# HGRN2 stage: scores of the two directions in separate PSUM banks, and a new interleaving of the per-head turn on the tensor, scalar and vector engines

A Trainium2 kernel in raw Bass, reviewed for correctness before it was run.

## The reference

~~~python
import math
import jax, jax.numpy as jnp
from jax import lax
import numpy as np
D_MODEL = 1024
BATCH = 1
SEQ = 512
DEPTH = 2
GRID_W = 64
CTX_LEN = 256
N_MIXERS = 3
RMS_EPS = 1e-6
CONV_WIDTH = 3
HGRN_HEADS = 8
HGRN_HEAD_DIM = D_MODEL // HGRN_HEADS
HGRN_CHUNK = 32
S5_GROUP = 16
S5_GROUPS = D_MODEL // S5_GROUP
S5_STATE = 64
S5_MIN_STEP = 1e-3
S5_MAX_STEP = 1e-1
S5_CLIP = 1e-4
PEER_HEADS = 8
PEER_NKEYS = 128
PEER_EXPERTS = PEER_NKEYS * PEER_NKEYS
PEER_QDIM = 256
PEER_HALF = PEER_QDIM // 2
PEER_TOPK = 16
PEER_BLOCK = 128
PEER_V_SCALE = 0.5
kernel_name = 'hybrid_conv_hgrn2_s5_peer_dit'
def _n_layers_of(kind):
    return len(range(kind, DEPTH, N_MIXERS))
def rms_norm(x, g):
    xf = x.astype(jnp.float32)
    y = xf * lax.rsqrt(jnp.mean(xf * xf, axis=-1, keepdims=True) + RMS_EPS)
    return (y * g.astype(jnp.float32)).astype(x.dtype)
def adaln(cond, w, b):
    return jnp.split(jax.nn.silu(cond) @ w + b, 6, axis=-1)
def modulate(h, shift, scale):
    return h * (1 + scale) + shift
def centred_conv3(z, k):
    pad = [(0, 0)] * (z.ndim - 2) + [(1, 1), (0, 0)]
    zp = jnp.pad(z, pad)
    return zp[..., :-2, :] * k[0] + zp[..., 1:-1, :] * k[1] + zp[..., 2:, :] * k[2]
def short_conv_mixer(h, w_in, k, w_out, rows):
    gate_b, gate_c, v = jnp.split(h @ w_in, 3, axis=-1)
    z = gate_c * v
    if rows is None:
        zc = centred_conv3(z, k)
    else:
        bn, t, ch = z.shape
        zc = centred_conv3(z.reshape(bn, rows, GRID_W, ch), k).reshape(bn, t, ch)
    return (gate_b * zc) @ w_out
def gla_chunk_scan(q, k, v, g, s0):
    bn, t, nh, dk = q.shape
    L = HGRN_CHUNK
    n = t // L
    def chunks(a):
        return a.reshape(bn, n, L, nh, a.shape[-1]).transpose(1, 0, 2, 3, 4)
    q, k, v, g = chunks(q), chunks(k), chunks(v), chunks(g)
    b = jnp.cumsum(g, axis=2)
    b_mid = b[:, :, L // 2:L // 2 + 1]
    scores = jnp.einsum('nblhk,nbmhk->nbhlm', q * jnp.exp(b - b_mid), k * jnp.exp(b_mid - b))
    tri = jnp.tril(jnp.ones((L, L), dtype=bool))
    o_intra = jnp.einsum('nbhlm,nbmhv->nblhv', jnp.where(tri, scores, 0.0), v)
    q_dec = q * jnp.exp(b)
    k_dec = k * jnp.exp(b[:, :, -1:] - b)
    decay = jnp.exp(b[:, :, -1])
    def step(s, xs):
        qd, kd, vv, dc = xs
        o = jnp.einsum('blhk,bhkv->blhv', qd, s)
        s = dc[..., None] * s + jnp.einsum('blhk,blhv->bhkv', kd, vv)
        return s, o
    s_last, o_inter = lax.scan(step, s0, (q_dec, k_dec, v, decay))
    o = (o_intra + o_inter).transpose(1, 0, 2, 3, 4).reshape(bn, t, nh, v.shape[-1])
    return o, s_last
def hgrn2_mixer(hc, hx, w_in, lb, norm_g, w_out):
    def project(h):
        bn, t, _ = h.shape
        heads = lambda a: a.astype(jnp.float32).reshape(bn, t, HGRN_HEADS, HGRN_HEAD_DIM)
        q, i, zf_fwd, zf_bwd, zg = jnp.split(h @ w_in, 5, axis=-1)
        dirs = []
        for d, zf in enumerate((zf_fwd, zf_bwd)):
            f = heads(lb[d] + (1.0 - lb[d]) * jax.nn.sigmoid(zf.astype(jnp.float32)))
            dirs.append((1.0 - f, jnp.log(f)))
        return heads(jax.nn.silu(q)), heads(i), dirs, zg
    qc, vc, dc, zgc = project(hc)
    qx, vx, dx, zgx = project(hx)
    s0 = jnp.zeros((hc.shape[0], HGRN_HEADS, HGRN_HEAD_DIM, HGRN_HEAD_DIM), jnp.float32)
    fl = lambda a: jnp.flip(a, axis=1)
    oc_f, sc_f = gla_chunk_scan(qc, dc[0][0], vc, dc[0][1], s0)
    ox_f, _ = gla_chunk_scan(qx, dx[0][0], vx, dx[0][1], sc_f)
    oc_b, sc_b = gla_chunk_scan(fl(qc), fl(dc[1][0]), fl(vc), fl(dc[1][1]), s0)
    ox_b, _ = gla_chunk_scan(fl(qx), fl(dx[1][0]), fl(vx), fl(dx[1][1]), sc_b)
    def readout(o, zg):
        bn, t = o.shape[:2]
        on = rms_norm(o, norm_g.reshape(HGRN_HEADS, HGRN_HEAD_DIM)).reshape(bn, t, D_MODEL)
        return (on.astype(zg.dtype) * jax.nn.silu(zg)) @ w_out
    return readout(oc_f + fl(oc_b), zgc), readout(ox_f + fl(ox_b), zgx)
def s5_discretise(lam_re, lam_im, log_step, b_re, b_im):
    step = jnp.exp(log_step.astype(jnp.float32))[:, None]
    lr = jnp.minimum(lam_re.astype(jnp.float32), -S5_CLIP)
    li = lam_im.astype(jnp.float32)
    ar, ai = step * lr, step * li
    mag = jnp.exp(ar)
    abar_r, abar_i = mag * jnp.cos(ai), mag * jnp.sin(ai)
    den = lr * lr + li * li
    fr = ((abar_r - 1.0) * lr + abar_i * li) / den
    fi = (abar_i * lr - (abar_r - 1.0) * li) / den
    br, bi = b_re.astype(jnp.float32), b_im.astype(jnp.float32)
    bbar_r = fr[..., None] * br - fi[..., None] * bi
    bbar_i = fr[..., None] * bi + fi[..., None] * br
    return (ar, ai), (abar_r, abar_i), (bbar_r, bbar_i)
def diag_ssm_scan(log_a, abar, bu, s0):
    bu_r, bu_i = bu
    if s0 is not None:
        s_r, s_i = s0
        bu_r = bu_r.at[:, 0].add(abar[0] * s_r - abar[1] * s_i)
        bu_i = bu_i.at[:, 0].add(abar[0] * s_i + abar[1] * s_r)
    counts = jnp.ones((1, bu_r.shape[1], 1, 1), jnp.float32)
    def combine(e1, e2):
        n1, r1, i1 = e1
        n2, r2, i2 = e2
        mag = jnp.exp(n2 * log_a[0])
        ang = n2 * log_a[1]
        pr, pi = mag * jnp.cos(ang), mag * jnp.sin(ang)
        return n1 + n2, pr * r1 - pi * i1 + r2, pr * i1 + pi * r1 + i2
    _, sr, si = lax.associative_scan(combine, (counts, bu_r, bu_i), axis=1)
    return sr, si
def s5_mixer(hc, hx, lam_re, lam_im, log_step, b_re, b_im, c_re, c_im, d_skip, w_glu):
    def groups(h):
        return h.astype(jnp.float32).reshape(h.shape[0], h.shape[1], S5_GROUPS, S5_GROUP)
    uc, ux = groups(hc), groups(hx)
    d_g = d_skip.astype(jnp.float32).reshape(S5_GROUPS, S5_GROUP)
    yc, yx = d_g * uc, d_g * ux
    for dn in range(2):
        log_a, abar, bbar = s5_discretise(lam_re[dn], lam_im[dn], log_step[dn], b_re, b_im)
        order = (lambda a: a) if dn == 0 else (lambda a: jnp.flip(a, axis=1))
        def drive(u):
            return (jnp.einsum('btgh,gph->btgp', u, bbar[0]), jnp.einsum('btgh,gph->btgp', u, bbar[1]))
        def read(s):
            return (jnp.einsum('btgp,ghp->btgh', s[0], c_re[dn].astype(jnp.float32))
                    - jnp.einsum('btgp,ghp->btgh', s[1], c_im[dn].astype(jnp.float32)))
        sc = diag_ssm_scan(log_a, abar, drive(order(uc)), None)
        sx = diag_ssm_scan(log_a, abar, drive(order(ux)), (sc[0][:, -1], sc[1][:, -1]))
        yc = yc + order(read(sc))
        yx = yx + order(read(sx))
    def glu(y, h):
        z = jax.nn.gelu(y.reshape(h.shape).astype(jnp.float32), approximate=False).astype(h.dtype)
        val, gate = jnp.split(z @ w_glu, 2, axis=-1)
        return val * jax.nn.sigmoid(gate)
    return glu(yc, hc), glu(yx, hx)
def peer_ffn(h, w_q, keys, u_tab, v_tab):
    bn, t, _ = h.shape
    q = (h @ w_q).astype(jnp.float32).reshape(bn, t, PEER_HEADS, 2, PEER_HALF)
    s = jnp.einsum('bthcd,hckd->bthck', q, keys.astype(jnp.float32))
    s_top, i_top = lax.top_k(s, PEER_TOPK)
    cand_s = (s_top[..., 0, :, None] + s_top[..., 1, None, :]).reshape(bn, t, PEER_HEADS, PEER_TOPK * PEER_TOPK)
    cand_i = (i_top[..., 0, :, None] * PEER_NKEYS + i_top[..., 1, None, :]).reshape(bn, t, PEER_HEADS, PEER_TOPK * PEER_TOPK)
    best_s, pos = lax.top_k(cand_s, PEER_TOPK)
    idx = jnp.take_along_axis(cand_i, pos, axis=-1)
    gates = jax.nn.softmax(best_s, axis=-1)
    n_blocks = bn * t // PEER_BLOCK
    n_sel = PEER_HEADS * PEER_TOPK
    hb = h.reshape(n_blocks, PEER_BLOCK, D_MODEL)
    ib = idx.reshape(n_blocks, PEER_BLOCK, n_sel)
    gb = gates.astype(h.dtype).reshape(n_blocks, PEER_BLOCK, n_sel)
    def experts(args):
        hh, ii, gg = args
        pre = jnp.einsum('ced,cd->ce', jnp.take(u_tab, ii, axis=0), hh)
        act = jax.nn.gelu(pre.astype(jnp.float32), approximate=False).astype(hh.dtype)
        return jnp.einsum('ce,ced->cd', act * gg, jnp.take(v_tab, ii, axis=0))
    return lax.map(experts, (hb, ib, gb)).reshape(bn, t, D_MODEL)
def setup_inputs(seed: int = 0) -> dict:
    key = jax.random.key(seed)
    ks = iter(jax.random.split(key, 40))
    nrm = lambda shape, scale: scale * jax.random.normal(next(ks), shape, jnp.float32)
    n_a, n_b, n_c = (_n_layers_of(kk) for kk in range(N_MIXERS))
    D = D_MODEL
    inv = D ** -0.5
    G, P, GC = S5_GROUPS, S5_STATE, S5_GROUP
    lam_im0 = math.pi * jnp.arange(P, dtype=jnp.float32)
    return {
        'x': nrm((BATCH, SEQ, D), 1.0),
        'c': nrm((BATCH, D), 1.0),
        'ctx': nrm((BATCH, CTX_LEN, D), 1.0),
        'c_ctx': nrm((D,), 1.0),
        'ada_w': nrm((DEPTH, D, 6 * D), 0.5 * inv),
        'ada_b': nrm((DEPTH, 6 * D), 0.02),
        'norm1_g': 1.0 + nrm((DEPTH, D), 0.02),
        'norm2_g': 1.0 + nrm((DEPTH, D), 0.02),
        'conv_w_in': nrm((n_a, D, 3 * D), inv),
        'conv_k': nrm((n_a, CONV_WIDTH, D), CONV_WIDTH ** -0.5),
        'conv_w_out': nrm((n_a, D, D), inv),
        'hgrn_w_in': nrm((n_b, D, 5 * D), inv),
        'hgrn_lb': nrm((DEPTH, 2, D), 0.1),
        'hgrn_norm_g': 1.0 + nrm((n_b, D), 0.02),
        'hgrn_w_out': nrm((n_b, D, D), inv),
        's5_lambda_re': -0.5 + nrm((n_c, 2, G, P), 0.01),
        's5_lambda_im': lam_im0 + nrm((n_c, 2, G, P), 0.01),
        's5_log_step': jax.random.uniform(next(ks), (n_c, 2, G), jnp.float32, math.log(S5_MIN_STEP), math.log(S5_MAX_STEP)),
        's5_b_re': nrm((n_c, G, P, GC), (2 * GC) ** -0.5),
        's5_b_im': nrm((n_c, G, P, GC), (2 * GC) ** -0.5),
        's5_c_re': nrm((n_c, 2, G, GC, P), (2 * P) ** -0.5),
        's5_c_im': nrm((n_c, 2, G, GC, P), (2 * P) ** -0.5),
        's5_d': nrm((n_c, D), 1.0),
        's5_w_glu': nrm((n_c, D, 2 * D), inv),
        'peer_w_q': nrm((DEPTH, D, PEER_HEADS * PEER_QDIM), inv),
        'peer_keys': nrm((DEPTH, PEER_HEADS, 2, PEER_NKEYS, PEER_HALF), PEER_HALF ** -0.5),
        'peer_u': nrm((DEPTH, PEER_EXPERTS, D), inv),
        'peer_v': nrm((DEPTH, PEER_EXPERTS, D), PEER_V_SCALE),
        'final_g': 1.0 + nrm((D,), 0.02),
    }
def reference(x, c, ctx, c_ctx, ada_w, ada_b, norm1_g, norm2_g, conv_w_in, conv_k, conv_w_out,
              hgrn_w_in, hgrn_lb, hgrn_norm_g, hgrn_w_out, s5_lambda_re, s5_lambda_im, s5_log_step,
              s5_b_re, s5_b_im, s5_c_re, s5_c_im, s5_d, s5_w_glu, peer_w_q, peer_keys, peer_u, peer_v,
              final_g):
    rows = x.shape[1] // GRID_W
    lb_soft = jax.nn.softmax(hgrn_lb.astype(jnp.float32), axis=0)
    lower_bounds = jnp.cumsum(lb_soft, axis=0) - lb_soft[0]
    xc = ctx
    for i in range(DEPTH):
        kind, j = i % N_MIXERS, i // N_MIXERS
        last = i == DEPTH - 1
        mx = [m[:, None, :] for m in adaln(c, ada_w[i], ada_b[i])]
        mc = adaln(c_ctx, ada_w[i], ada_b[i]) if (not last or kind != 0) else None
        hx = modulate(rms_norm(x, norm1_g[i]), mx[0], mx[1])
        if kind == 0:
            yx = short_conv_mixer(hx, conv_w_in[j], conv_k[j], conv_w_out[j], rows)
            yc = None if last else short_conv_mixer(modulate(rms_norm(xc, norm1_g[i]), mc[0], mc[1]),
                                                     conv_w_in[j], conv_k[j], conv_w_out[j], None)
        else:
            hc = modulate(rms_norm(xc, norm1_g[i]), mc[0], mc[1])
            if kind == 1:
                yc, yx = hgrn2_mixer(hc, hx, hgrn_w_in[j], lower_bounds[i], hgrn_norm_g[j], hgrn_w_out[j])
            else:
                yc, yx = s5_mixer(hc, hx, s5_lambda_re[j], s5_lambda_im[j], s5_log_step[j], s5_b_re[j],
                                  s5_b_im[j], s5_c_re[j], s5_c_im[j], s5_d[j], s5_w_glu[j])
        x = x + mx[2] * yx
        x = x + mx[5] * peer_ffn(modulate(rms_norm(x, norm2_g[i]), mx[3], mx[4]),
                                 peer_w_q[i], peer_keys[i], peer_u[i], peer_v[i])
        if not last:
            xc = xc + mc[2] * yc
            xc = xc + mc[5] * peer_ffn(modulate(rms_norm(xc, norm2_g[i]), mc[3], mc[4]),
                                       peer_w_q[i], peer_keys[i], peer_u[i], peer_v[i])
    return rms_norm(x, final_g)
_drawn_inputs = setup_inputs
def setup_inputs(seed=0):
    import zlib
    import numpy as np
    out = dict(_drawn_inputs(seed))
    spreads = {}
    factors = {'ctx': 8.0,
     'c_ctx': 8.0,
     'norm1_g': 2.881,
     'norm2_g': 26.456,
     'hgrn_lb': 8.0,
     'hgrn_norm_g': 42.514,
     'final_g': 2.717}
    for name, (base, spread) in spreads.items():
        noise = np.random.default_rng([zlib.crc32(name.encode()), seed]).standard_normal(out[name].shape)
        drawn = base * np.exp(spread * noise) if base else spread * noise
        out[name] = __import__('jax').numpy.asarray(drawn.astype(out[name].dtype))
    for name, factor in factors.items():
        out[name] = (out[name] * factor).astype(out[name].dtype)
    return out
~~~

## The kernel before

This version passed the check below.

Parts that the change does not touch are left out, as marked.

~~~python
from contextlib import ExitStack
import concourse.bass as bass
from concourse import mybir
from concourse.alu_op_type import AluOpType as ALU
ACT = mybir.ActivationFunctionType
AX = mybir.AxisListType
F32 = mybir.dt.float32
F32R = mybir.dt.float32r
BF16 = mybir.dt.bfloat16
U32 = mybir.dt.uint32
P = 128
D = 1024
KC = D // P
SEQ, CTX = 512, 256
TOK = SEQ + CTX
GRID_W = 64
HEADS = 8
TOPK = 16
NKEYS = 128
LISTS = 2 * HEADS
CHUNK = 32
XCH = SEQ // CHUNK
CCH = CTX // CHUNK
NCH = XCH + CCH
EPS = 1e-6
LOWEST = -3.0e38
RAW = 4
SPLIT = 2
STAGE_T = 32
QUAD = 4
GROUPS = NKEYS // QUAD
SPARSE = (2, 1)
LEAD = (16, 20)
UBUF = 4
VBUF = (8, 4)
def banks(tokens):
    return [(t0, min(512, tokens - t0)) for t0 in range(0, tokens, 512)]
class Trunk:
    def __init__(self, nc, ctx, a):
        self.nc, self.a = nc, a
        def sb(name, shape, dt=F32):
            return ctx.enter_context(nc.sbuf_tensor(name, shape, dt))
        def sem(name):
            return ctx.enter_context(nc.semaphore(name))
# ... lines 45 to 61 left out
        self.psum = ctx.enter_context(nc.psum_tensor("psum", [P, 8, 512], F32))
# ... lines 63 to 74 left out
    def sem(self, name):
        self.own.append(self.own_ctx.enter_context(self.nc.semaphore(name)))
# ... lines 77 to 91 left out
    def load(self, sp, src, i, slot, n_raw, turn):
        sp.wait_ge(self.lo_done, i + (self.tiles + RAW - n_raw + 1))
        sp.dma_start(self.raw[:, slot, :], src).then_inc(self.raw_in[slot], 16)
    def hi(self, act, i, slot, s, turn):
        act.wait_ge(self.raw_in[slot], turn * 16 + (self.raw_at[slot] + 16))
        act.wait_ge(self.tile_done, i + (self.tiles + 1 - len(self.more)))
        act.activation(self.weights(s)[0], self.raw[:, slot, :], ACT.Copy).then_inc(self.hi_done, 1)
    def hi_of_next(self, act, i, slot, s, turn):
# ... lines 100 to 102 left out
    def lo(self, pool, i, slot, s):
        pool.wait_ge(self.hi_done, i + (self.tiles + 1))
        hi, lo = self.weights(s)
        pool.tensor_tensor(lo, self.raw[:, slot, :], hi.bitcast(F32), ALU.subtract).then_inc(self.lo_done, 1)
    def context_h(self, scope, tag):
        self.hc_hi = scope.enter_context(self.nc.sbuf_tensor("hc_hi" + tag, [P, KC, CTX], F32R))
        self.hc_lo = scope.enter_context(self.nc.sbuf_tensor("hc_lo" + tag, [P, KC, CTX], F32R))
    def moving(self, tokens):
        x = [(self.h_hi[:, :, 0:min(tokens, SEQ)], self.h_lo[:, :, 0:min(tokens, SEQ)])]
        return x + ([(self.hc_hi[:], self.hc_lo[:])] if tokens == TOK else [])
    def product(self, pe, i, s, moving, ks=range(KC), w=None):
        if ks[0] == 0:
            pe.wait_ge(self.lo_done, i + (self.tiles + RAW + 1))
# ... lines 116 to 141 left out
def stage_front(t, nxt):
    nc, a = t.nc, t.a
    with ExitStack() as ctx:
        sb = lambda n, s, d=F32: ctx.enter_context(nc.sbuf_tensor(n, s, d))
# ... lines 146 to 153 left out
        SLOTS = 3
# ... lines 155 to 168 left out
        N = 6 * D // 512
        FIRST = 4
# ... lines 171 to 173 left out
        with nc.Block() as block:
            @block.sync
            def _(sp):
# ... lines 177 to 188 left out
                for x in range(RAW):
                    sp.dma_start(t.raw[:, x, :], nxt(x)).then_inc(t.raw_in[x], 16)
            @block.gpsimd
            def _(pool):
# ... lines 193 to 195 left out
                pool.iota(t.iota[:], pattern=[[1, P]], base=0, channel_multiplier=0,
                          allow_small_or_imprecise_dtypes=True).then_inc(const_done, 1)
                pool.wait_ge(id_zero, 1)
                pool.affine_select(out=t.ident[:], in_=t.ident[:], compare_op=ALU.not_equal, fill=1.0,
# ... lines 200 to 242 left out
            def _(pe):
                def rows(n):
                    pe.wait_ge(aw_in[n % SLOTS], 16 * (n // SLOTS + 1))
                    if n >= 2:
# ... lines 247 to 336 left out
def stage_norm(t, layer, n, tokens):
# ... lines 338 to 342 left out
    with ExitStack() as ctx:
        sb = lambda nm, s, d=F32: ctx.enter_context(nc.sbuf_tensor(nm + tag, s, d))
# ... lines 345 to 423 left out
def stage_conv(t, y_hi, y_lo, nxt):
    nc = t.nc
    T = TOK
    n = 3 * KC
    BODY = 12
    ADA_SLOTS = 6
    ADA = 48 * BODY // n
    with ExitStack() as ctx:
        sb = lambda nm, s, d=F32: ctx.enter_context(nc.sbuf_tensor(nm, s, d))
# ... lines 433 to 447 left out
        STEPS = 5
        with nc.Block() as block:
# ... lines 450 to 470 left out
            def _(act):
                def load(i):
                    t.load(act, t.a["conv_w_in"][i] if i < n else nxt(i - n), i, i % RAW, RAW, None)
                def evac(i):
                    c = i // 3
                    if i % 3 == 0:
# ... lines 477 to 493 left out
            def _(dve):
# ... lines 495 to 507 left out
                with dve.Fori(0, n // BODY) as q:
                    for m in range(BODY // 3):
# ... lines 510 to 519 left out
                        kk = kern[:, bass.ds(c, 1), :].rearrange("p a n -> p (a n)")
                        dve.tensor_scalar(zc[:], z[:], kk[:, 1:2], None, ALU.mult).then_inc(conv_step, 1)
                        s = 1
                        for tap in (0, 2):
# ... lines 524 to 555 left out
def stage_mix_out(t, layer, w_name, tokens, moving, nxt, ready=RAW, y=None):
    nc = t.nc
    segs = [(0, SEQ, 0)] + ([(SEQ, CTX, 1)] if tokens == TOK else [])
    with ExitStack() as ctx:
        tmp = ctx.enter_context(nc.sbuf_tensor(f"mix{layer}", [P, 2, tokens], F32))
        copied, added = t.sem(f"mix_copied{layer}"), t.sem(f"mix_added{layer}")
        y_hi_done, y_lo_done = t.sem(f"y_hi_done{layer}"), t.sem(f"y_lo_done{layer}")
        with nc.Block() as block:
# ... lines 564 to 581 left out
            def _(act):
                def evac(i):
                    t.wait_product(act, i)
                    if i >= 2:
# ... lines 586 to 612 left out
def stage_rank(t, layer, tokens, top, top_i, h_tok, nxt):
# ... lines 614 to 617 left out
    with ExitStack() as ctx:
        sb = lambda nm, s, d=F32: ctx.enter_context(nc.sbuf_tensor(nm + tag, s, d))
# ... lines 620 to 626 left out
        S = SPARSE[layer]
# ... lines 628 to 747 left out
def stage_gates(t, layer, tokens, top, top_i, h_tok, idx, weight, g_dram, act_dram):
    nc = t.nc
    S = SPARSE[layer]
# ... lines 751 to 755 left out
    GB = P // 4
# ... lines 757 to 759 left out
    K = TOPK
    STAGES, STAGE_G = P // STAGE_T, STAGE_T // 4
    EQ, OJ, W = 2, 2, SPLIT + 1
# ... lines 763 to 765 left out
    with ExitStack() as ctx:
        sb = lambda nm, s, d=F32: ctx.enter_context(nc.sbuf_tensor(nm + tag, s, d))
# ... lines 768 to 800 left out
        END = NKEYS * KC
        def start(b):
            return (lead + b * per) * KC
        def at(g):
            return start(g // GB) + g % GB * gap + gap // 2
        group_at = {at(g): g for g in range(dense * GB)}
# ... lines 807 to 1086 left out
def stage_experts(t, layer, tokens, idx, weight, g_dram, act_dram, nxt=None):
    nc = t.nc
    S = SPARSE[layer]
    Td = tokens - S * P
    NB = VBUF[layer]
# ... lines 1092 to 1094 left out
    A = 4
    with ExitStack() as ctx:
        sb = lambda nm, s, d=F32: ctx.enter_context(nc.sbuf_tensor(nm + tag, s, d))
# ... lines 1098 to 1108 left out
        with nc.Block() as block:
            @block.sync
            def _(sp):
# ... lines 1112 to 1115 left out
                def quad_load(q):
                    sp.wait_ge(gated, q * QUAD + 1)
                    sp.dma_start(gt[:, bass.ds(q % 2, 1), :].rearrange("p a x -> p (a x)"),
                                 g_dram[bass.ds(q, 1)].rearrange("a i n x -> i (a n x)")).then_inc(g_in, 16)
                def quad(q, more):
                    for i in range(QUAD):
                        c = q * QUAD + i
# ... lines 1123 to 1142 left out
            def _(pool):
                rows = t.a[f"peer_v{layer}"].rearrange("j i d -> (j i) d")
                pool.memset(acc[:], 0.0).then_inc(sum_zero, 1)
                for d in range(S * n):
                    if d >= NB:
                        pool.wait_ge(v_used, S + d - NB + 1)
                    pool.indirect_dma_start(
                        out=vbuf[:, d % NB], out_offset=None, in_=rows,
                        in_offset=bass.IndirectOffsetOnAxis(ap=idx[:, d % S, d // S:d // S + 1], axis=0)).then_inc(
                            v_in[d % NB], 16)
                if nxt is not None:
                    pool.wait_ge(t.lo_done, n + (t.tiles + RAW))
                    for x in range(SPLIT):
                        t.lo(pool, n + x, x, x)
            @block.tensor
            def _(pe):
                def quad(q, begin, end):
                    for i in range(QUAD):
# ... lines 1161 to 1163 left out
                        for d in range(KC):
                            vh, vl = (v[:, s, d * P:(d + 1) * P] for v in (t.w_hi, t.w_lo))
                            out = t.psum[:, d, 0:Td]
                            pe.matmul(out, vh, a_hi[:, s], start=(begin and i == 0), stop=False)
                            pe.matmul(out, vh, a_lo[:, s], start=False, stop=False)
                            last = pe.matmul(out, vl, a_hi[:, s], start=False, stop=(end and i == QUAD - 1))
                        last.then_inc(t.tile_done, 1)
                quad(0, True, False)
                with pe.Fori(1, last_q) as q:
                    quad(q, False, False)
                quad(last_q, False, True)
                pe.wait_ge(v_used, S + S * n)
                for s in range(S):
                    pe.wait_ge(out_done, 2 * s + 2)
                    for d in range(KC):
                        last = pe.transpose(t.psum[:, 2 * s + d // 4, (d % 4) * P:(d % 4 + 1) * P],
                                            acc[:, s, d * P:(d + 1) * P], t.ident[:])
                    last.then_inc(turned, 1)
            @block.scalar
            def _(act):
                def high(c, i):
                    act.wait_ge(gated, c + (QUAD + 2))
                    act.wait_ge(t.tile_done, c + (t.tiles + 1))
                    act.activation(a_hi[:, i % 2], act_f[:, i % A], ACT.Copy).then_inc(ahi_done, 1)
                def quad(q, more):
                    for i in range(QUAD):
                        c = q * QUAD + i
                        if more or i < QUAD - 1:
                            high(c + 1, i + 1)
                        if more or i < QUAD - 2:
                            t.hi(act, c + 2, (i + 2) % RAW, i % SPLIT, q + (i + 2) // RAW)
                for i in range(SPLIT):
                    act.sem_inc(t.acc_free[i], n // SPLIT)
                high(0, 0)
                with act.Fori(0, last_q) as q:
                    quad(q, True)
                quad(last_q, False)
                if nxt is not None:
                    for x in range(SPLIT):
                        t.hi(act, n + x, x, x, n // RAW)
            @block.vector
            def _(dve):
# ... lines 1206 to 1216 left out
                def add_row(q, c, i, s):
# ... lines 1218 to 1221 left out
                    dve.scalar_tensor_tensor(out=acc[:, s], in0=vbuf[:, slot],
                                             scalar=weight[:, s, bass.ds(c, 1)], in1=acc[:, s], op0=ALU.mult,
                                             op1=ALU.add).then_inc(v_used, 1)
                def quad(q, more):
                    for i in range(QUAD):
                        c = q * QUAD + i
                        nxt = more or i < QUAD - 1
                        if nxt:
                            gate(q + (i + 1) // QUAD, c + 1, (i + 1) % QUAD, (i + 1) % A)
                            t.lo(dve, c + 1, (i + 1) % RAW, (i + 1) % SPLIT)
                        add_row(q, c, i, 0)
                        if nxt:
                            low(c + 1, (i + 1) % A)
                        for s in range(1, S):
# ... lines 1236 to 1240 left out
                with dve.Fori(0, last_q) as q:
                    quad(q, True)
                quad(last_q, False)
                t.wait_product(dve, n - 1)
                for d in range(KC):
                    x = t.xT[:, d, 0:Td]
                    dve.scalar_tensor_tensor(out=x, in0=t.psum[:, d, 0:Td], scalar=t.mod[:, layer, 0, 40 + d:41 + d],
                                             in1=x, op0=ALU.mult, op1=ALU.add).then_inc(out_done, 1)
                for s in range(S):
                    dve.wait_ge(turned, s + 1)
                    t0 = Td + s * P
                    for d in range(KC):
                        x = t.xT[:, d, t0:t0 + P]
                        dve.scalar_tensor_tensor(out=x, in0=t.psum[:, 2 * s + d // 4, (d % 4) * P:(d % 4 + 1) * P],
                                                 scalar=t.mod[:, layer, int(t0 >= SEQ), 40 + d:41 + d], in1=x,
                                                 op0=ALU.mult, op1=ALU.add).then_inc(out_done, 1)
# ... lines 1257 to 1259 left out
def stage_hgrn(t, y, nxt):
    nc = t.nc
    n, PER, BODY, N_RAW = 5 * HEADS, 5, 10, 2
    LAYER = 1
    MID = (CHUNK // 2, CHUNK - 1 - CHUNK // 2)
    LAST = (CHUNK - 1, 0)
    ORDER = ([XCH + c for c in range(CCH)] + list(range(XCH)),
             [XCH + CCH - 1 - c for c in range(CCH)] + [XCH - 1 - c for c in range(XCH)])
    KV = [(s, d) for s in range(NCH - 1) for d in range(2)]
    ROWS = P // CHUNK
    KVG = [KV[i:i + 2 * ROWS] for i in range(0, len(KV), 2 * ROWS)]
    BLOCK = [[ORDER[d][ROWS * x] // ROWS for x in range(NCH // ROWS)] for d in range(2)]
    BLK = TOK // P
    with ExitStack() as ctx:
        sb = lambda nm, s, d=F32: ctx.enter_context(nc.sbuf_tensor(nm, s, d))
# ... lines 1275 to 1277 left out
        e = [sb(f"e{d}", [P, TOK]) for d in range(2)]
        qm = [sb(f"qm{d}", [P, SEQ]) for d in range(2)]
        km = [sb(f"km{d}", [P, SEQ]) for d in range(2)]
        qd = [sb(f"qd{d}", [P, SEQ]) for d in range(2)]
        dc = [sb(f"dc{d}", [P, NCH]) for d in range(2)]
        reset = sb("reset", [P, TOK])
        vT, qs, zs = sb("vT", [P, TOK]), sb("qs", [P, SEQ]), sb("zs", [P, 2, SEQ])
        v_tok = sb("v_tok", [P, BLK, P])
        v_by_chunk = sb("v_by_chunk", [P, BLK, ROWS, P])
        kd_tok = [sb(f"kd_tok{d}", [P, BLK, P]) for d in range(2)]
        probs = [sb(f"probs{d}", [P, SEQ]) for d in range(2)]
        same = [sb(f"same{d}", [P, P]) for d in range(2)]
        state = [t.raw[:, N_RAW:RAW].rearrange("p a (c x) -> p (a c) x", x=P), sb("state1", [P, XCH, P])]
        names = ("reset_done", "mask_done", "f_in", "v_in", "q_in", "z_in", "f_done", "k_done", "ln_done", "b_done",
                 "d1", "d1_exp", "m_done", "d2", "d2_exp", "kd_done", "b_exp", "qd_done", "dc_done",
                 "tok_mm", "tok_cp", "score_mm", "prob_done", "kv_mm", "st_done", "kv_free", "o_mm", "o_cp",
                 "osq", "osum", "oroot", "orstd", "on", "y_done", "vc_zero", "vc_done")
        S = {x: t.sem("h_" + x) for x in names}
        def turns(eng, turn):
# ... lines 1297 to 1300 left out
            turn(HEADS // 2 - 1, 1, 0)
        xv = lambda ap: ap[:, 0:SEQ].rearrange("p (c l) -> p c l", l=CHUNK)
        av = lambda ap: ap[:].rearrange("p (c l) -> p c l", l=CHUNK)
        o = e[0][:, 0:SEQ]
        osq = e[1][:, 0:SEQ]
        orn, ony = km[0][:], km[1][:]
        with nc.Block() as block:
            @block.sync
            def _(sp):
                for i in range(SPLIT, n + SPLIT):
                    t.load(sp, t.a["hgrn_w_in"][i] if i < n else nxt(i - n), i, i % N_RAW, N_RAW, None)
            @block.gpsimd
            def _(pool):
# ... lines 1314 to 1320 left out
                for d in range(2):
                    sv = same[d][:].rearrange("p (c l) -> p c l", l=CHUNK)
                    sign = 1 if d == 0 else -1
                    pool.wait_ge(S["mask_done"], m)
                    pool.affine_select(out=sv, in_=sv, compare_op=ALU.is_ge, fill=0.0, base=0,
                                       pattern=[[sign * CHUNK, P // CHUNK], [sign, CHUNK]],
                                       channel_multiplier=-sign).then_inc(S["mask_done"], 1)
                    m += 1
                    pool.wait_ge(S["mask_done"], m)
                    pool.affine_select(out=sv, in_=sv, compare_op=ALU.is_ge, fill=0.0,
                                       base=0 if d == 0 else CHUNK - 1,
                                       pattern=[[-sign * CHUNK, P // CHUNK], [0, CHUNK]],
                                       channel_multiplier=sign).then_inc(S["mask_done"], 1)
                    m += 1
                pool.memset(v_by_chunk[:], 0.0).then_inc(S["vc_zero"], 1)
                def lo(q, j):
                    t.lo(pool, q * BODY + j, j % N_RAW, j % SPLIT)
                def turn(q, u, more):
                    if more:
                        for i in range(PER):
                            lo(q, PER * (u + 1) + SPLIT + i)
                for j in range(SPLIT, PER + SPLIT):
                    lo(0, j)
                turns(pool, turn)
            @block.tensor
            def _(pe):
                def bank(x):
                    return t.psum[:, 4 + x]
                def tile(q, u, i, ks=range(KC)):
                    j = PER * u + i
                    t.product(pe, q * BODY + j, j % SPLIT, t.moving(TOK if i < 3 else SEQ), ks)
                def to_tokens(h, x):
                    src = (vT, kk[0], kk[1])[x]
                    if x == 0:
                        pe.wait_ge(S["v_in"], h + 1)
                    else:
                        pe.wait_ge(S["kd_done"], h * 2 + x)
                    pe.wait_ge(S["tok_cp"], h * 3 + (x + 1))
                    for g in range(BLK):
                        last = pe.transpose(bank(g // 4)[:, (g % 4) * P:(g % 4 + 1) * P],
                                            src[:, g * P:(g + 1) * P], t.ident[:])
                    last.then_inc(S["tok_mm"], 1)
                def scores(h, d):
                    pe.wait_ge(S["m_done"], h * 4 + 2 * d + 2)
                    pe.wait_ge(S["prob_done"], h * 2 + d + 1)
                    for g in range(SEQ // P):
                        sl = slice(g * P, (g + 1) * P)
                        last = pe.matmul(bank(2)[:, sl], km[d][:, sl], qm[d][:, sl], start=True, stop=True)
                    last.then_inc(S["score_mm"], 1)
                def key_values(h, between):
                    pe.wait_ge(S["tok_cp"], h * 3 + 4)
                    pe.wait_ge(S["vc_done"], h + 1)
                    pe.wait_ge(S["prob_done"], h * 2 + 3)
                    pe.wait_ge(S["o_cp"], h + 1)
                    for x in range(len(KVG)):
                        if between and x:
                            for i, ks in between[x - 1]:
                                tile(*i, ks)
                        pe.wait_ge(S["kv_free"], h * len(KVG) + (x + 1))
                        for d in range(2):
                            g = BLOCK[d][x]
                            last = pe.matmul(bank(2 * d + x % 2), kd_tok[d][:, g],
                                             v_by_chunk[:, g].rearrange("p r x -> p (r x)"),
                                             start=True, stop=True)
                        last.then_inc(S["kv_mm"], 1)
                def output(h):
                    pe.wait_ge(S["st_done"], h * len(KV) + len(KV))
                    for d in range(2):
                        for g in range(SEQ // P):
                            sl = slice(g * P, (g + 1) * P)
                            pe.matmul(bank(3)[:, sl], v_tok[:, g], probs[d][:, sl],
                                      start=(d == 0 and g == 0), stop=False, skip_group_check=True)
                    pe.wait_ge(S["qd_done"], h * 2 + 2)
                    for d in range(2):
                        for c in range(XCH):
                            sl = slice(c * CHUNK, (c + 1) * CHUNK)
                            last = pe.matmul(bank(3)[:, sl], state[d][:, c], qd[d][:, sl], start=False,
                                             stop=(d == 1 and c == XCH - 1), skip_group_check=True)
                    last.then_inc(S["o_mm"], 1)
                def turn(q, u, more):
                    h = q * 2 + u
                    nxt = lambda i: tile(q, u + 1, i) if more else None
                    nxt(0)
                    to_tokens(h, 0)
                    nxt(1)
                    for d in range(2):
                        to_tokens(h, d + 1)
                        scores(h, d)
                    if more:
                        at = (q, u + 1)
                        tile(*at, 2, range(KC // 2))
                        steps = [(i, k) for i in range(2, 5) for k in range(KC)][KC // 2:-KC // 2]
                        parts = [steps[x * len(steps) // 5:(x + 1) * len(steps) // 5] for x in range(5)]
                        key_values(h, [[(at + (i,), [k]) for i, k in part] for part in parts])
                    else:
                        key_values(h, None)
                    output(h)
                    if more:
                        tile(*at, 4, range(KC // 2, KC))
                    pe.wait_ge(S["osq"], h + 1)
                    pe.matmul(bank(2), t.ones[:], osq, start=True, stop=True).then_inc(S["osum"], 1)
                for x in ("tok_cp", "prob_done", "o_cp"):
                    pe.sem_inc(S[x], 1)
                pe.sem_inc(S["kv_free"], 2)
                for i in range(PER):
                    tile(0, 0, i)
                turns(pe, turn)
            @block.scalar
            def _(act):
                def hi(q, j):
                    t.hi(act, q * BODY + j, j % N_RAW, j % SPLIT, q * (BODY // N_RAW) + j // N_RAW)
                def evac(q, u, i, more=1):
                    j = PER * u + i
                    h = q * 2 + u
                    t.wait_product(act, q * BODY + j)
                    T = TOK if i < 3 else SEQ
                    dst = (f[0][:], f[1][:], vT[:], qs[:], zs[:, u % 2])[i]
                    func = (ACT.Sigmoid, ACT.Sigmoid, ACT.Copy, ACT.Silu, ACT.Silu)[i]
                    name = ("f_in", "f_in", "v_in", "q_in", "z_in")[i]
                    act.activation(dst, t.acc(j % SPLIT, T), func).then_inc(S[name], 1)
                    act.wait_ge(S[name], h * 2 + (i + 1) if i < 2 else h + 1)
                    act.sem_inc(t.acc_free[j % SPLIT], 1)
                    hi(q, j + SPLIT)
                def copy_tokens(h, x):
                    dst = (v_tok, kd_tok[0], kd_tok[1])[x]
                    act.wait_ge(S["tok_mm"], h * 3 + (x + 1))
                    for g0, g1 in ((0, 4), (4, BLK)):
                        last = act.activation(dst[:, g0:g1], t.psum[:, 4 + g0 // 4, 0:(g1 - g0) * P].rearrange(
                            "p (g x) -> p g x", x=P), ACT.Copy)
                    last.then_inc(S["tok_cp"], 1)
                def logs(h):
                    for d in range(2):
                        act.wait_ge(S["k_done"], h * 2 + (d + 1))
                        act.activation(f[d][:], f[d][:], ACT.Ln).then_inc(S["ln_done"], 1)
                def turn(q, u, more):
                    h = q * 2 + u
                    nxt = lambda i: evac(q, u + 1, i, more) if more else None
                    for d in range(2):
                        act.wait_ge(S["b_done"], h * 2 + (d + 1))
                        act.wait_ge(S["d2"], h * 2 + (d + 1))
                        act.activation(e[d][:], e[d][:], ACT.Exp).then_inc(S["d2_exp"], 1)
                        act.wait_ge(S["d1"], h * 2 + (d + 1))
                        act.activation(km[d][:], qm[d][:], ACT.Exp, scale=-1.0).then_inc(S["d1_exp"], 1)
                        act.wait_ge(S["d1_exp"], h * 4 + (2 * d + 1))
                        act.activation(qm[d][:], qm[d][:], ACT.Exp).then_inc(S["d1_exp"], 1)
                    for d in range(2):
                        act.activation(qd[d][:], b[d][:, 0:SEQ], ACT.Exp).then_inc(S["b_exp"], 1)
                        act.activation(dc[d][:].unsqueeze(2), av(b[d])[:, :, LAST[d]:LAST[d] + 1],
                                       ACT.Exp).then_inc(S["dc_done"], 1)
                    nxt(0)
                    copy_tokens(h, 0)
                    nxt(1)
                    copy_tokens(h, 1)
                    copy_tokens(h, 2)
                    if more:
                        logs(h + 1)
                    nxt(2)
                    act.wait_ge(S["qd_done"], h * 2 + 2)
                    nxt(3)
                    act.wait_ge(S["o_mm"], h + 1)
                    act.activation(o, t.psum[:, 7], ACT.Copy).then_inc(S["o_cp"], 1)
                    act.wait_ge(S["o_cp"], h + 2)
                    act.activation(osq, o, ACT.Square).then_inc(S["osq"], 1)
                    nxt(4)
                    act.wait_ge(S["osum"], h + 1)
                    act.activation(orn, t.psum[:, 6], ACT.Sqrt, bias=t.eps[:], scale=1.0 / P).then_inc(S["oroot"], 1)
                for i in range(PER):
                    evac(0, 0, i)
                    if i == 1:
                        logs(0)
                turns(act, turn)
            @block.vector
            def _(dve):
                bcl = lambda ap, c: ap.to_broadcast([P, c, CHUNK])
                hs = lambda ap, h: ap[:, bass.ds(h, 1)]
                def decays(h):
                    for d in range(2):
                        dve.wait_ge(S["f_in"], h * 2 + (d + 1))
                        dve.tensor_scalar(f[d][:], f[d][:], hs(t.lb[:, 1, d], h), hs(t.lb[:, 0, d], h), ALU.mult,
                                          ALU.add).then_inc(S["f_done"], 1)
                        dve.wait_ge(S["f_done"], h * 2 + (d + 1))
                        dve.tensor_scalar(kk[d][:], f[d][:], -1.0, 1.0, ALU.mult, ALU.add).then_inc(S["k_done"], 1)
                    for d in range(2):
                        dve.wait_ge(S["ln_done"], h * 2 + (d + 1))
                        w = slice(None) if d == 0 else slice(None, None, -1)
                        dve.tensor_tensor_scan(b[d][:, w], reset[:], f[d][:, w], 0.0, ALU.mult,
                                               ALU.add).then_inc(S["b_done"], 1)
                def turn(q, u, more):
                    h = q * 2 + u
                    dve.wait_ge(S["q_in"], h + 1)
                    for d in range(2):
                        dve.wait_ge(S["b_done"], h * 2 + (d + 1))
                        dve.tensor_tensor(av(e[d]), bcl(av(b[d])[:, :, LAST[d]:LAST[d] + 1], NCH), av(b[d]),
                                          ALU.subtract).then_inc(S["d2"], 1)
                        dve.tensor_tensor(xv(qm[d]), xv(b[d]), bcl(xv(b[d])[:, :, MID[d]:MID[d] + 1], XCH),
                                          ALU.subtract).then_inc(S["d1"], 1)
                    for d in range(2):
                        dve.wait_ge(S["d1_exp"], h * 4 + 2 * d + 2)
                        dve.tensor_tensor(km[d][:], km[d][:], kk[d][:, 0:SEQ], ALU.mult).then_inc(S["m_done"], 1)
                        dve.tensor_tensor(qm[d][:], qm[d][:], qs[:], ALU.mult).then_inc(S["m_done"], 1)
                        dve.wait_ge(S["d2_exp"], h * 2 + d + 1)
                        dve.wait_ge(S["m_done"], h * 4 + 2 * d + 1)
                        dve.tensor_tensor(kk[d][:], kk[d][:], e[d][:], ALU.mult).then_inc(S["kd_done"], 1)
                    dve.wait_ge(S["tok_cp"], h * 3 + 2)
                    for r in range(ROWS):
                        rows = slice(r * CHUNK, (r + 1) * CHUNK)
                        last = dve.tensor_copy(v_by_chunk[rows, :, r], v_tok[rows])
                    last.then_inc(S["vc_done"], 1)
                    for d in range(2):
                        dve.wait_ge(S["b_exp"], h * 2 + d + 1)
                        dve.tensor_tensor(qd[d][:], qd[d][:], qs[:], ALU.mult).then_inc(S["qd_done"], 1)
                    dve.wait_ge(S["mask_done"], 6)
                    for d in range(2):
                        dve.wait_ge(S["score_mm"], h * 2 + d + 1)
                        t.settle(dve)
                        dve.copy_predicated(probs[d][:].rearrange("p (g l) -> p g l", l=P),
                                            same[d][:].bitcast(U32).unsqueeze(1).to_broadcast([P, SEQ // P, P]),
                                            t.psum[:, 6].rearrange("p (g l) -> p g l", l=P)).then_inc(S["prob_done"], 1)
                    dve.wait_ge(S["dc_done"], h * 2 + 2)
                    if more:
                        dve.wait_ge(S["tok_mm"], h * 3 + 3)
                        decays(h + 1)
                    at = 0
                    for x, grp in enumerate(KVG):
                        dve.wait_ge(S["kv_mm"], h * len(KVG) + x + 1)
                        for s, d in grp:
                            c = ORDER[d][s]
                            r = c % ROWS
                            kv = t.psum[:, 4 + 2 * d + x % 2, r * P:(r + 1) * P]
                            dst = state[d][:, ORDER[d][max(s + 1, CCH)]]
                            if s == 0:
                                ins = dve.tensor_copy(dst, kv)
                            else:
                                dve.wait_ge(S["st_done"], h * len(KV) + at - 1)
                                ins = dve.scalar_tensor_tensor(
                                    out=dst, in0=state[d][:, ORDER[d][max(s, CCH)]], scalar=dc[d][:, c:c + 1],
                                    in1=kv, op0=ALU.mult, op1=ALU.add)
                            ins.then_inc(S["st_done"], 1)
                            at += 1
                        dve.wait_ge(S["st_done"], h * len(KV) + at)
                        dve.sem_inc(S["kv_free"], 1)
                    dve.wait_ge(S["oroot"], h + 1)
# ... lines 1563 to 1576 left out
def hybrid_trunk(nc, a):
    with ExitStack() as ctx:
        t = Trunk(nc, ctx, a)
        dense = [T - S * P for T, S in zip((TOK, SEQ), SPARSE)]
        g_dram = [nc.dram_tensor(f"gates{i}", [GROUPS, P, T // STAGE_T, QUAD * STAGE_T], F32, kind="Internal").ap()
                  for i, T in enumerate(dense)]
        act_dram = [nc.dram_tensor(f"acts{i}", [NKEYS, P, T], F32, kind="Internal").ap() for i, T in enumerate(dense)]
        tile = lambda name: lambda x: a[name][x]
        for layer, tokens in enumerate((TOK, SEQ)):
            with ExitStack() as mix:
                t.context_h(mix, f"m{layer}")
                if layer == 0:
                    stage_front(t, tile("conv_w_in"))
                    y_hi = mix.enter_context(nc.sbuf_tensor("y_hi", [P, KC, TOK], F32R))
                    y_lo = mix.enter_context(nc.sbuf_tensor("y_lo", [P, KC, TOK], F32R))
                    stage_conv(t, y_hi, y_lo, tile("conv_w_out"))
                    stage_mix_out(t, layer, "conv_w_out", tokens,
                                  [(y_hi[:, :, t0:t0 + w], y_lo[:, :, t0:t0 + w]) for t0, w in banks(TOK)],
                                  tile("peer_w_q0"))
                else:
                    stage_norm(t, layer, 0, TOK)
                    y = mix.enter_context(nc.sbuf_tensor("y_heads", [P, KC, SEQ], F32))
                    stage_hgrn(t, y, tile("hgrn_w_out"))
                    stage_mix_out(t, layer, "hgrn_w_out", tokens, t.moving(SEQ), tile("peer_w_q1"), SPLIT, y)
            with ExitStack() as pick:
                S = SPARSE[layer]
                sb = lambda n, s, d=F32: pick.enter_context(nc.sbuf_tensor(f"{n}{layer}", s, d))
                idx, weight = sb("expert_idx", [P, S, P], U32), sb("expert_weight", [P, S, P])
                with ExitStack() as lists:
                    sb = lambda n, s, d=F32: lists.enter_context(nc.sbuf_tensor(f"{n}{layer}", s, d))
                    h_tok = sb("h_tok", [P, S, D])
                    top, top_i = sb("top", [P, tokens // P, LISTS, TOPK]), sb("top_i", [P, tokens // P, LISTS, TOPK], U32)
                    with ExitStack() as h:
                        if tokens == TOK:
                            t.context_h(h, f"p{layer}")
                        stage_norm(t, layer, 1, tokens)
                        stage_rank(t, layer, tokens, top, top_i, h_tok, tile(f"peer_u{layer}"))
                    stage_gates(t, layer, tokens, top, top_i, h_tok, idx, weight, g_dram[layer], act_dram[layer])
                stage_experts(t, layer, tokens, idx, weight, g_dram[layer], act_dram[layer],
                              tile("hgrn_w_in") if layer == 0 else None)
            if layer == 0:
                t.retire()
        stage_norm(t, 1, 2, SEQ)
def kernel(**inputs):
# ... lines 1621 to 1624 left out
    def cols(v):
        v = v.reshape(v.shape[:-1] + (-1, P))
        return np.moveaxis(v, -1, 0)
    def tiles(w):
        k, m = w.shape
        return w.reshape(k // P, P, m // P, P).transpose(2, 1, 0, 3).reshape(m // P, P, k)
    def grouped(w, order):
        tl = tiles(w).reshape(-1, KC, P, D)
        return tl[order].transpose(1, 0, 2, 3).reshape(-1, P, D)
    send = {
        "x": i["x"][0].T.reshape(KC, P, SEQ).transpose(1, 0, 2),
# ... lines 1636 to 1657 left out
    send = {k: np.ascontiguousarray(v) for k, v in send.items()}
    nc = bacc.Bacc("TRN2", target_bir_lowering=False, num_devices=1)
    a = {k: nc.dram_tensor("in_" + k, v.shape, mybir.dt.from_np(v.dtype), kind="ExternalInput").ap()
         for k, v in send.items()}
    a["out"] = nc.dram_tensor("out_x", (P, KC, SEQ), F32, kind="ExternalOutput").ap()
    hybrid_trunk(nc, a)
    r = run_bass_kernel_spmd(nc, [{"in_" + k: v for k, v in send.items()}], core_ids=[0])
    out = r.results[0]["out_x"]
    return np.ascontiguousarray(out.transpose(2, 1, 0)).reshape(1, SEQ, D)
~~~

## The change

The change shortens the per-head critical path of `stage_hgrn`. The two directions' score matmuls go to separate PSUM banks, so the second need not wait for the first to be masked. Pieces of the next head's projection tiles are spread into gaps on the tensor engine. The scalar engine starts the next weight split, the next head's first evacuation and the value copy before the decay exponentials. The vector engine splits the by-chunk copies and moves the `qd` product behind the masking.

~~~diff
--- before.py
+++ after.py
@@ -1361,12 +1361,13 @@
                                             src[:, g * P:(g + 1) * P], t.ident[:])
                     last.then_inc(S["tok_mm"], 1)
                 def scores(h, d):
                     pe.wait_ge(S["m_done"], h * 4 + 2 * d + 2)
-                    pe.wait_ge(S["prob_done"], h * 2 + d + 1)
+                    pe.wait_ge(S["prob_done"], h * 2 + 1)
+                    pe.wait_ge(S["o_cp"], h + 1)
                     for g in range(SEQ // P):
                         sl = slice(g * P, (g + 1) * P)
-                        last = pe.matmul(bank(2)[:, sl], km[d][:, sl], qm[d][:, sl], start=True, stop=True)
+                        last = pe.matmul(bank(2 + d)[:, sl], km[d][:, sl], qm[d][:, sl], start=True, stop=True)
                     last.then_inc(S["score_mm"], 1)
                 def key_values(h, between):
                     pe.wait_ge(S["tok_cp"], h * 3 + 4)
                     pe.wait_ge(S["vc_done"], h + 1)
@@ -1403,21 +1404,24 @@
                     nxt(0)
                     to_tokens(h, 0)
                     nxt(1)
                     for d in range(2):
+                        if more:
+                            tile(q, u + 1, 2, range(2 * d, 2 * d + 2))
                         to_tokens(h, d + 1)
                         scores(h, d)
                     if more:
                         at = (q, u + 1)
-                        tile(*at, 2, range(KC // 2))
                         steps = [(i, k) for i in range(2, 5) for k in range(KC)][KC // 2:-KC // 2]
                         parts = [steps[x * len(steps) // 5:(x + 1) * len(steps) // 5] for x in range(5)]
                         key_values(h, [[(at + (i,), [k]) for i, k in part] for part in parts])
                     else:
                         key_values(h, None)
+                    if more:
+                        tile(*at, 4, range(KC // 2, KC - 2))
                     output(h)
                     if more:
-                        tile(*at, 4, range(KC // 2, KC))
+                        tile(*at, 4, range(KC - 2, KC))
                     pe.wait_ge(S["osq"], h + 1)
                     pe.matmul(bank(2), t.ones[:], osq, start=True, stop=True).then_inc(S["osum"], 1)
                 for x in ("tok_cp", "prob_done", "o_cp"):
                     pe.sem_inc(S[x], 1)
@@ -1428,9 +1432,9 @@
             @block.scalar
             def _(act):
                 def hi(q, j):
                     t.hi(act, q * BODY + j, j % N_RAW, j % SPLIT, q * (BODY // N_RAW) + j // N_RAW)
-                def evac(q, u, i, more=1):
+                def evac(q, u, i, more=1, split=False):
                     j = PER * u + i
                     h = q * 2 + u
                     t.wait_product(act, q * BODY + j)
                     T = TOK if i < 3 else SEQ
@@ -1439,9 +1443,10 @@
                     name = ("f_in", "f_in", "v_in", "q_in", "z_in")[i]
                     act.activation(dst, t.acc(j % SPLIT, T), func).then_inc(S[name], 1)
                     act.wait_ge(S[name], h * 2 + (i + 1) if i < 2 else h + 1)
                     act.sem_inc(t.acc_free[j % SPLIT], 1)
-                    hi(q, j + SPLIT)
+                    if i or not split:
+                        hi(q, j + SPLIT)
                 def copy_tokens(h, x):
                     dst = (v_tok, kd_tok[0], kd_tok[1])[x]
                     act.wait_ge(S["tok_mm"], h * 3 + (x + 1))
                     for g0, g1 in ((0, 4), (4, BLK)):
@@ -1453,9 +1458,13 @@
                         act.wait_ge(S["k_done"], h * 2 + (d + 1))
                         act.activation(f[d][:], f[d][:], ACT.Ln).then_inc(S["ln_done"], 1)
                 def turn(q, u, more):
                     h = q * 2 + u
-                    nxt = lambda i: evac(q, u + 1, i, more) if more else None
+                    nxt = lambda i: evac(q, u + 1, i, more, True) if more else None
+                    if more:
+                        hi(q, PER * (u + 1) + SPLIT)
+                    nxt(0)
+                    copy_tokens(h, 0)
                     for d in range(2):
                         act.wait_ge(S["b_done"], h * 2 + (d + 1))
                         act.wait_ge(S["d2"], h * 2 + (d + 1))
                         act.activation(e[d][:], e[d][:], ACT.Exp).then_inc(S["d2_exp"], 1)
@@ -1466,12 +1475,10 @@
                     for d in range(2):
                         act.activation(qd[d][:], b[d][:, 0:SEQ], ACT.Exp).then_inc(S["b_exp"], 1)
                         act.activation(dc[d][:].unsqueeze(2), av(b[d])[:, :, LAST[d]:LAST[d] + 1],
                                        ACT.Exp).then_inc(S["dc_done"], 1)
-                    nxt(0)
-                    copy_tokens(h, 0)
+                    copy_tokens(h, 1)
                     nxt(1)
-                    copy_tokens(h, 1)
                     copy_tokens(h, 2)
                     if more:
                         logs(h + 1)
                     nxt(2)
@@ -1513,30 +1520,34 @@
                         dve.tensor_tensor(av(e[d]), bcl(av(b[d])[:, :, LAST[d]:LAST[d] + 1], NCH), av(b[d]),
                                           ALU.subtract).then_inc(S["d2"], 1)
                         dve.tensor_tensor(xv(qm[d]), xv(b[d]), bcl(xv(b[d])[:, :, MID[d]:MID[d] + 1], XCH),
                                           ALU.subtract).then_inc(S["d1"], 1)
+                    dve.wait_ge(S["tok_cp"], h * 3 + 2)
+                    def by_chunk(r0, r1):
+                        for r in range(r0, r1):
+                            rows = slice(r * CHUNK, (r + 1) * CHUNK)
+                            last = dve.tensor_copy(v_by_chunk[rows, :, r], v_tok[rows])
+                        return last
+                    by_chunk(0, ROWS // 2)
                     for d in range(2):
                         dve.wait_ge(S["d1_exp"], h * 4 + 2 * d + 2)
                         dve.tensor_tensor(km[d][:], km[d][:], kk[d][:, 0:SEQ], ALU.mult).then_inc(S["m_done"], 1)
                         dve.tensor_tensor(qm[d][:], qm[d][:], qs[:], ALU.mult).then_inc(S["m_done"], 1)
                         dve.wait_ge(S["d2_exp"], h * 2 + d + 1)
                         dve.wait_ge(S["m_done"], h * 4 + 2 * d + 1)
                         dve.tensor_tensor(kk[d][:], kk[d][:], e[d][:], ALU.mult).then_inc(S["kd_done"], 1)
-                    dve.wait_ge(S["tok_cp"], h * 3 + 2)
-                    for r in range(ROWS):
-                        rows = slice(r * CHUNK, (r + 1) * CHUNK)
-                        last = dve.tensor_copy(v_by_chunk[rows, :, r], v_tok[rows])
-                    last.then_inc(S["vc_done"], 1)
-                    for d in range(2):
-                        dve.wait_ge(S["b_exp"], h * 2 + d + 1)
-                        dve.tensor_tensor(qd[d][:], qd[d][:], qs[:], ALU.mult).then_inc(S["qd_done"], 1)
+                    by_chunk(ROWS // 2, ROWS).then_inc(S["vc_done"], 1)
                     dve.wait_ge(S["mask_done"], 6)
                     for d in range(2):
                         dve.wait_ge(S["score_mm"], h * 2 + d + 1)
                         t.settle(dve)
                         dve.copy_predicated(probs[d][:].rearrange("p (g l) -> p g l", l=P),
                                             same[d][:].bitcast(U32).unsqueeze(1).to_broadcast([P, SEQ // P, P]),
-                                            t.psum[:, 6].rearrange("p (g l) -> p g l", l=P)).then_inc(S["prob_done"], 1)
+                                            t.psum[:, 6 + d].rearrange("p (g l) -> p g l", l=P)).then_inc(
+                                                S["prob_done"], 1)
+                    for d in range(2):
+                        dve.wait_ge(S["b_exp"], h * 2 + d + 1)
+                        dve.tensor_tensor(qd[d][:], qd[d][:], qs[:], ALU.mult).then_inc(S["qd_done"], 1)
                     dve.wait_ge(S["dc_done"], h * 2 + 2)
                     if more:
                         dve.wait_ge(S["tok_mm"], h * 3 + 3)
                         decays(h + 1)
~~~

## The check

The check is the build for the chip, then a run in the instruction-level simulator with its race detector on. The run must end, and the outputs must be finite and agree with the reference within bounds. The ways it can end:

A. it passes
B. a data race: two accesses to the same memory (SBUF, PSUM or DRAM) that nothing orders, a PSUM bank conflict among them
C. a semaphore race: a wait that different increments can meet, or an increment or clear that is not ordered with a wait and can change what the wait sees
D. deadlock or hang: instructions wait on each other for ever, whether the build finds the cycle, the simulator stops, or the run times out
E. NaN or inf turns up in an output or on the way
F. wrong values: finite, but they differ from the reference by more than the check allows
G. a read of memory that was never written or still holds another tile's data, or an access out of bounds
H. the build refuses the kernel: no space, an operand or instruction that the hardware rules do not allow, or a check of the builder such as low-precision accumulation
I. the chip stops the program with an error

## The review, before the run

Numbers are for head h. The helpers `wait_product` and the body of `product` are not shown. They are taken as waits on `tile_done`, and on `lo_done` and `acc_free`.

**Score banks: safe.** `scores` writes bank 6 for d=0 and bank 7 for d=1.
- Bank 7 was last read by the scalar copy into `o`. `o_cp` is seeded with 1, so `pe.wait_ge(S["o_cp"], h + 1)` means h copies are done.
- `prob_done >= 2h+1` means both masks of head h-1 are done.
- The root's read of bank 6 is covered because the vector engine waits `oroot` before producing the next `m_done`.
- Earlier state products in both banks are covered by `st_done` in `output`.
- `key_values` still waits `prob_done >= 2h+3` before reusing either bank.

**Tile pieces: complete.** Tile 2 gets k 0–1 and 2–3. `steps` covers (2,4) to (4,3), which is 16 steps. Tile 4 then gets 4–5 and 6–7. Every k is issued once and in order.

**Weight split: safe.** `hi(q, PER * (u + 1) + SPLIT)` is the call that `evac` now skips for i=0. It waits for the tile that last used that weight slot, so it does not need the evacuation. The order of `hi_done` increments is unchanged.

**Deadlock: none found.**
- The vector engine's earlier wait `tok_cp >= 3h+2` needs value copy 0. That copy needs `v_in` and `tok_cp >= 3h+1`, both from before this turn, and tile 0.
- Tile 2's first piece needs accumulator 0 released, which `nxt(0)` does early.
- `to_tokens(h, 2)` needs `tok_cp >= 3h+3`, and `copy_tokens(h, 1)` now precedes `nxt(1)`.
- `decays(h+1)` needs `nxt(1)` and `logs`, and both come before `nxt(2)`.

**Vector reorder: safe.**
- `v_by_chunk` was last read by matmuls whose `kv_mm` the vector engine has already waited for.
- `vc_done` sits on the last copy.
- `qd` still precedes `decays(h+1)`, which rewrites `b`, and `nxt(3)` still waits `qd_done` before rewriting `qs`.

**`f[0]`: the doubtful place.** `nxt(0)` writes `f[0]` for head h+1. The vector engine's `tensor_tensor_scan(b[d][:, w], reset[:], f[d][:, w], ...)` reads `f[0]` for head h. Before the change, `nxt(0)` came after the loop with `act.wait_ge(S["b_done"], h * 2 + (d + 1))` for both directions. Now it comes before that loop.

For h ≥ 1 another chain holds.
- In turn h-1 the scalar engine waits `o_mm >= h`.
- The tensor engine raises that only after `st_done >= 46h`.
- The vector engine's state updates follow `decays(h)` in its queue.

For h = 0 there is no earlier turn. The scalar engine's last wait on the vector engine is `k_done >= 2` in `logs(0)`. The scans come later than that, since in `decays` they follow both `k_done` increments in the vector engine's queue. After that:
- The scalar engine evacuates tiles 2, 3 and 4, issues `hi` for tile 7, then waits for product 5.
- Tile 5 is the tensor engine's first work in `turn(0, 0)`. Its inputs depend on `lo_done` (GpSimd, from scalar `hi_done`) and on `acc_free` (scalar).
- None of these passes through the vector engine, and `to_tokens(0, 0)` comes after tile 5.

So the sigmoid of head 1 into `f[0]` has no edge from head 0's forward scan, a write after read across engines. In time the scan probably finishes first, because several tiles' matmuls lie in between, so values would likely be right. A detector that follows semaphore ordering should still report it in the first turn. `f[1]` is safe, because `nxt(1)` still follows the `b_done` waits.

**Numerics.** The arithmetic is unchanged.

The least trusted place is `nxt(0)` ahead of the `b_done` wait in the scalar engine's first turn.

A 0.10, B 0.82, C 0.02, D 0.03, E 0.005, F 0.01, G 0.005, H 0.01, I 0.00

Forecast: B

## The result

The version failed with a data race.

~~~text
RaceCondition: Single-core race (core 0)
WRITE(f0) without proper synchronization with prior op READ(f0) which is DVE instruction #2609, but this WRITE is only synchronized with DVE instructions through #2608.
Prior Instruction I-18801 : DVE TensorScalarPtr wait:S[h_ln_done]>=1 out=[dt.float32@b0_set:[[768, 128], [1, 768]]] in=[dt.float32@reset_set:[[768, 128], [1, 768]], 0, dt.float32@f0_set:[[768, 128], [1, 768]]] op0=AluOpType.mult reverse0=False op1=AluOpType.add reverse1=False apply_transpose=False is_tensor_scalar_addr=False is_scalar_tensor_tensor=True is_tensor_tensor_scan=True negate_second_output=False  update:S[h_b_done]++1
Current Instruction I-18435 : ACT Activation wait:S[tile_product_done]>=R[Activation_tmp_18430] out=[dt.float32@f0_set:[[768, 128], [1, 768]]] in=[dt.float32@psum_set+1024:[[4096, 128], [1, 768]], 0, 1, 0] func=ActivationFunctionType.Sigmoid  update:S[h_f_in]++1
~~~

## The repair

A later version passed the same check. Against the failing version:

~~~diff
--- before.py
+++ after.py
@@ -1456,18 +1456,19 @@
                 def logs(h):
                     for d in range(2):
                         act.wait_ge(S["k_done"], h * 2 + (d + 1))
                         act.activation(f[d][:], f[d][:], ACT.Ln).then_inc(S["ln_done"], 1)
                 def turn(q, u, more):
                     h = q * 2 + u
                     nxt = lambda i: evac(q, u + 1, i, more, True) if more else None
                     if more:
                         hi(q, PER * (u + 1) + SPLIT)
+                    act.wait_ge(S["b_done"], h * 2 + 1)
                     nxt(0)
                     copy_tokens(h, 0)
                     for d in range(2):
                         act.wait_ge(S["b_done"], h * 2 + (d + 1))
                         act.wait_ge(S["d2"], h * 2 + (d + 1))
                         act.activation(e[d][:], e[d][:], ACT.Exp).then_inc(S["d2_exp"], 1)
                         act.wait_ge(S["d1"], h * 2 + (d + 1))
                         act.activation(km[d][:], qm[d][:], ACT.Exp, scale=-1.0).then_inc(S["d1_exp"], 1)
                         act.wait_ge(S["d1_exp"], h * 4 + (2 * d + 1))
~~~

## Why

**Which instructions the message names.** The prior read is a scan with `wait:S[h_ln_done]>=1` and an update of `h_b_done`. It comes from this line in `decays`:

`dve.tensor_tensor_scan(b[d][:, w], reset[:], f[d][:, w], 0.0, ALU.mult,`

Its wait is `h * 2 + (d + 1)`, which equals 1 only for h = 0 and d = 0. The read is therefore head 0's forward scan of `f[0]`.

The current instruction is a Sigmoid on the scalar engine that writes `f0`, which is `evac` with i = 0. Its source lies 1024 elements into PSUM. The body of `t.acc` is left out. If the second accumulator starts there, the tile number is odd. That fits tile 5 (`PER * 1 + 0`), the evacuation that `nxt(0)` makes for head 1 in the first turn.

**How the order was lost.** Before the change, `nxt(0)` followed the loop holding `act.wait_ge(S["b_done"], h * 2 + (d + 1))`. Both scans had finished reading `f` before `f[0]` was overwritten. The change moved `nxt(0)` and `copy_tokens(h, 0)` ahead of that loop.

Before `nxt(0)` in the first turn, the scalar engine's last wait on the vector engine is `act.wait_ge(S["k_done"], h * 2 + (d + 1))` in `logs(0)`, with value 2. The instruction that raises `k_done` to 2 is the `tensor_scalar` that writes `kk[1]`. In `decays` it directly precedes the scan of `f[0]`. The message says the write is ordered through DVE #2608 and the read is #2609, which fits those two neighbours.

The scan runs after the first Ln because it waits for `ln_done`, but before head 1's Sigmoid only by timing. After `logs(0)` the scalar engine evacuates tiles 2, 3 and 4, issues `hi` for tile 7 and waits for tile 5's product. In the lines shown, that product depends on the tensor, GpSimd and scalar engines and on the sync engine's weight loads. No link goes through the vector engine after `k_done`.

**Why the first turn.** For h ≥ 1 the scalar engine has already waited `act.wait_ge(S["o_mm"], h + 1)` in the previous turn. The output matmuls wait for `st_done`, and the vector engine makes those increments after `decays(h)` in its own order. That chain covers the scans of head h. Head 0 has no earlier turn.

**The repair.** One line is added: `act.wait_ge(S["b_done"], h * 2 + 1)` before `nxt(0)`. Each head raises `b_done` twice, the d = 0 scan first. At head 0 the value 1 means the forward scan has completed, and the increment sits on that scan itself. The write after read is now ordered by a semaphore, so the line cures the fault and does not merely silence the check.

The value need not be `h * 2 + 2`. `f[1]` is rewritten by `nxt(1)`, which still follows the loop that waits for both scans. For h ≥ 1 the new wait repeats an order that already held. It cannot hang at head 0, because what the scan needs from the scalar engine is `evac(0, 0, 0)`, `evac(0, 0, 1)` and `logs(0)`, which precede the new wait in that engine's order.

The other parts of the change stayed as they were and the repaired version passed. Among these are the split score banks, the spread tile pieces, the early `hi`, the split by-chunk copies and the moved `qd` product. None of them is part of the fault.

**What is not settled.** No run shows wrong values from the failing version. Whether the Sigmoid would ever overtake the scan is not known. The identity of #2608 is inferred from the code order.

## On a chip

The hazard is real on a chip: the Trainium skill's "Trainium Architecture — The Big Picture" says the engines run independently and that unsynchronised access to the same memory is a real hazard. If the scan were late, head 0's forward cumulative log decay would be built partly from head 1's sigmoid values. By the code, several evacuations and a whole tile's matmuls lie between, so the scan would probably finish first, but nothing enforces it and no chip run is shown.

## The review in hindsight

The review found the fault and chose the right letter. The step that decided it was asking which wait still ordered `nxt(0)` against the scan once it stood ahead of the `b_done` loop, and asking it separately for h ≥ 1 and h = 0. For later heads it found the chain through `o_mm` and `st_done`. For head 0 it found that the last wait was `k_done >= 2`, which matches the message's "only synchronized with DVE instructions through #2608". It also said rightly that `f[1]` was safe, which the repair bears out by waiting only for the first scan.

One small slip lies elsewhere: "Tile 2's first piece needs accumulator 0 released". In the first turn tile 2 of the next head is j = 7, so `j % SPLIT` is 1 and the accumulator is 1. Tile 5 uses the same one, so the conclusion that `nxt(0)` releases it stands.

## What to carry to other kernels

When an evacuation or any write is moved earlier on one engine, list the waits it used to stand behind, and for each buffer it overwrites find what now orders it after the last reader on another engine. Do this for the first trip on its own. An order that later trips inherit from the previous trip's end may not exist there. A reader's completion must be waited for through an increment on that reader or on something ordered after its completion: an increment on the instruction just before it leaves the read open.
